# A change to a kernel

A Trainium2 kernel in raw Bass for eight cores. Each change is traced through the code before it is run; then its result is given, and at the end why.

## The inputs

From the reference program:

~~~python
D_MODEL = 1024
BATCH = 8
SEQ = 2048
DEPTH = 1
PLE_DIM = 256
ROPE_THETA = 500000.0
EPS = 1e-6
NEG_INF = -1e30
MIX_WIDTH = D_MODEL
MLA_V_DIM = 64
MLA_NOPE_DIM = 64
MLA_ROPE_DIM = 32
MLA_QK_DIM = MLA_NOPE_DIM + MLA_ROPE_DIM
MLA_WIDTH = MIX_WIDTH // 2
MLA_HEADS = MLA_WIDTH // MLA_V_DIM
MLA_Q_RANK = 3 * D_MODEL // 8
MLA_KV_RANK = 4 * MLA_V_DIM
Q_BLOCK = 128
DIL_HEAD_DIM = 64
DIL_WIDTH = MIX_WIDTH - MLA_WIDTH
DIL_HEADS = DIL_WIDTH // DIL_HEAD_DIM
DIL_ROT_DIM = DIL_HEAD_DIM // 4
DIL_PATTERNS = ((128, 1), (512, 4), (2048, 16))
IN_SPLITS = (MLA_Q_RANK, MLA_KV_RANK, MLA_ROPE_DIM, DIL_WIDTH, DIL_WIDTH, DIL_WIDTH)
IN_WIDTH = sum(IN_SPLITS)
PEER_KEYS = 128
PEER_EXPERTS = PEER_KEYS * PEER_KEYS
PEER_HEADS = 8
PEER_QDIM = 128
PEER_HALF = PEER_QDIM // 2
PEER_TOPK = 16
PEER_CHUNK = 128
def setup_inputs(seed: int = 0) -> dict:
    key = jax.random.key(seed)
    ks = jax.random.split(key, 24)
    f32 = jnp.float32
    def nrm(k, shape, scale):
        return jax.random.normal(k, shape, f32) * scale
    def gain(k, shape):
        return 1.0 + 0.01 * jax.random.normal(k, shape, f32)
    L = DEPTH
    return {
        "x": nrm(ks[0], (BATCH, SEQ, D_MODEL), 1.0),
        "p": nrm(ks[1], (DEPTH, BATCH, SEQ, PLE_DIM), 1.0),
        "g_mix": gain(ks[2], (L, D_MODEL)),
        "w_in": nrm(ks[3], (L, D_MODEL, IN_WIDTH), D_MODEL ** -0.5),
        "g_cq": gain(ks[4], (L, MLA_Q_RANK)),
        "w_uq": nrm(ks[5], (L, MLA_Q_RANK, MLA_HEADS * MLA_QK_DIM), MLA_Q_RANK ** -0.5),
        "g_ckv": gain(ks[6], (L, MLA_KV_RANK)),
        "w_ukv": nrm(ks[7], (L, MLA_KV_RANK, MLA_HEADS * (MLA_NOPE_DIM + MLA_V_DIM)), MLA_KV_RANK ** -0.5),
        "g_out_mla": gain(ks[8], (L, MLA_WIDTH)),
        "g_out_dil": gain(ks[9], (L, DIL_WIDTH)),
        "w_out": nrm(ks[10], (L, MIX_WIDTH, D_MODEL), MIX_WIDTH ** -0.5),
        "g_ffn": gain(ks[11], (L, D_MODEL)),
        "w_peer_q": nrm(ks[12], (L, D_MODEL, PEER_HEADS * PEER_QDIM), D_MODEL ** -0.5),
        "peer_keys1": nrm(ks[13], (L, PEER_KEYS, PEER_HALF), PEER_HALF ** -0.5),
        "peer_keys2": nrm(ks[14], (L, PEER_KEYS, PEER_HALF), PEER_HALF ** -0.5),
        "peer_u": nrm(ks[15], (L, PEER_EXPERTS, D_MODEL), D_MODEL ** -0.5),
        "peer_v": nrm(ks[16], (L, PEER_EXPERTS, D_MODEL), 0.5),
        "g_ple": gain(ks[17], (L, D_MODEL)),
        "w_ple_gate": nrm(ks[18], (L, D_MODEL, D_MODEL), D_MODEL ** -0.5),
        "w_ple_proj": nrm(ks[19], (L, PLE_DIM, D_MODEL), PLE_DIM ** -0.5),
        "g_final": gain(ks[20], (D_MODEL,)),
    }
~~~

## The kernel

This version passes the check below. Parts that the changes do not touch are left out, as marked.

~~~python
from contextlib import ExitStack
import numpy as np
import concourse.bass as bass
import concourse.mybir as mybir
from concourse.bass_utils import run_bass_kernel_spmd
F32 = mybir.dt.float32
BF16 = mybir.dt.bfloat16
I32 = mybir.dt.int32
U32 = mybir.dt.uint32
ALU = mybir.AluOpType
AF = mybir.ActivationFunctionType
AX = mybir.AxisListType
S = 2048
D = 1024
NT = 16
EPS = 1e-6
IN_W = 2208
NCORES = 8
MLA_SCALE = 96.0 ** -0.5
NEG = -1e30
TK = 19
IDX_STEP, GSUB_STEP, TRI_STEP = 9, 15, 18
NC = 65
NB = 4
PROJ = ((0, 384), (384, 672), (672, 1184), (1184, 1696), (1696, 2208))
UQ = ((0, 5), (5, 8))
class Sig:
    def __init__(self, sem, name, table, step):
        self.sem, self.name, self.table, self.step, self.n = sem, name, table, step, 0
    def then_inc(self, ins, key=None):
        ins.then_inc(self.sem, self.step)
        self.n += self.step
        if key is not None:
            self.table[self.name, key] = self.n
        return self.n
class Eng:
    def __init__(self, h):
        self.h, self.seen = h, {}
    def wait_ge(self, sig, key):
        self.wait_ge_n(sig, sig.table.get((sig.name, key), 1))
    def wait_ge_n(self, sig, value):
        if self.seen.get(sig.name, 0) < value:
            self.seen[sig.name] = value
            self.h.wait_ge(sig.sem, value)
class Banks:
    def __init__(self, name, tiles, table):
        self.name, self.tiles, self.table, self.n, self.held = name, tiles, table, 0, {}
    def take(self, key):
        k = self.n % len(self.tiles)
        self.n += 1
        before = self.held.get(k)
        self.held[k] = key
        self.table[self.name, key] = k
        return self.tiles[k], before
    def of(self, key):
        return self.tiles[self.table.get((self.name, key), 0)]
def build_pass(table):
# ... lines 58 to 60 left out
    def sig(name, step=1):
        if name not in sigs:
            sigs[name] = Sig(es.enter_context(nc.semaphore(name)), name, table, step)
        return sigs[name]
    def din(name, shape, dt=F32):
        return nc.dram_tensor(name, list(shape), dt, kind="ExternalInput").ap()
# ... lines 67 to 75 left out
    u_d = din("peer_u", [16384, D])
    v_d = din("peer_v", [16384, D])
    w_pg_d = din("w_ple_gate", [D, D])
    w_pp_d = din("w_ple_proj", [256, D])
    g_ffn_d = din("g_ffn", [D])
    g_fin_d = din("g_final", [D])
# ... lines 82 to 88 left out
    out_d = nc.dram_tensor("out", [S, D], F32, kind="ExternalOutput").ap()
    def scratch(name, shape, dt):
        return nc.dram_tensor(name, list(shape), dt, kind="Internal").ap()
    u16_d = scratch("u16", [16384, D], BF16)
    v16_d = scratch("v16", [16384, D], BF16)
# ... lines 94 to 101 left out
    arena = es.enter_context(nc.sbuf_tensor("s_arena", [128, 105700], BF16))
    def at(off, size, dt=BF16):
        v = arena[:, off // 2:(off + size) // 2]
        return v if dt == BF16 else v.bitcast(dt)
# ... lines 106 to 112 left out
    QT = at(44032, 32768).rearrange("p (h t) -> p h t", t=S)
    KT = at(76800, 32768).rearrange("p (h t) -> p h t", t=S)
# ... lines 115 to 156 left out
    KEPT = 3
# ... lines 158 to 167 left out
    def hk(off, dt):
        return at(off, 512, dt).rearrange("p (h k) -> p h k", h=8)
# ... lines 170 to 178 left out
    def scores_of(i):
        return kept[i] if i < KEPT else Sw[i % 2]
    XT = at(32768, 8192).rearrange("p (i c t) -> p i c t", i=4, c=8)
    def xn_of(i):
        return XT[:, i, :, :] if i < 4 else xnT[i % 2]
# ... lines 184 to 186 left out
    w_pg_sb = at(16384, 16384).rearrange("p (c n) -> p c n", n=D)
    gfin = at(159872, 4096, F32)
    w_pp_sb = at(163968, 4096).rearrange("p (c n) -> p c n", n=D)
# ... lines 190 to 199 left out
    psum = es.enter_context(nc.psum_tensor("p_all", [128, 4096], F32))
# ... lines 201 to 214 left out
    def b3(pt):
        return pt.rearrange("p (c t) -> p c t", t=128)
    def freed(use):
        kind, i = use[0], use[1:]
        return {
            "pj0": ("cnq", i), "pj1": ("krope", i), "pj2": ("qd", i), "pj3": ("kd", i), "pj4": ("vd", i),
            "cn": ("cnT", i), "uq0": ("q0", i), "uq1": ("q1", i), "ukv0": ("kn", i), "ukv1": ("vm", i),
            "qk": ("QKd", i), "q": ("QT", i), "k": ("KT", i), "ds": ("de", i),
            "s": ("pTe", i), "acc": ("o", i),
            "key": ("keysT", i), "gr": ("dg", i), "wo": ("h", i), "xn": ("xnT", i), "pq": ("qTp", i),
            "sc": ("Sw", i), "ix": ("idxT", i), "gm": ("stg", i), "a": ("ge", i), "y": ("y", i),
            "h3": ("h3T", i), "pt": ("pTt", i), "pg": ("gate", i), "pp": ("gp", i),
        }[kind]
    def wait_free(e, use):
        if use is not None:
            name, event = freed(use)
            e.wait_ge(sig(name), event)
    ATT = [(hd, qb) for hd in range(8) for qb in range(4)]
    PAIRS = [(hd, qb, kt) for hd, qb in ATT for kt in range(0, NT, 2)]
    def values(va, kt, hd):
        return va[:, kt, hd % 4, hd // 4 * 64:hd // 4 * 64 + 128]
    DHEADS = (0, 4, 1, 5, 2, 6, 3, 7)
    GROUPS = (("a", 0), ("a", 1), ("a", 2), ("a", 3), ("b", 0), ("b", 1), ("c", 0), ("b", 2), ("b", 3), ("c", 1))
    NG = 10
    WIDE = {"a": 16, "b": 4, "c": 1}
    NDG = NG * len(DHEADS)
    MASK_OF = {("a", 0): 0, ("a", 1): 256, ("a", 2): 256, ("a", 3): 512, ("b", 0): 1536, ("b", 1): 1536, ("b", 2): 1536,
# ... lines 242 to 278 left out
    def dealt(items, slots):
        out = {}
        for n, item in enumerate(items):
            out.setdefault(slots[n * len(slots) // len(items)], []).append(item)
        return out
    PRE = [(it, k) for it in range(NT + 2) for k in range(5)]
    pre_items = [x for j in range(5) for x in fill_items(j, j - 1 if j else None)]
    PRE_FILL = dealt(pre_items, range(17, len(PRE)))
    TICKS = []
    for gc in range(16 * NB):
# ... lines 289 to 296 left out
    FIRST = {a: n for n, (a, b) in enumerate(TICKS) if a is not None and a[0] % 16 == 0 and a[1] == 0}
    BEGIN = [FIRST[(16 * b, 0)] for b in range(NB)]
    FILL = {}
# ... lines 300 to 302 left out
    POST = {}
# ... lines 304 to 309 left out
    NTICKS = max(POST.values()) + 11
    def pset(i):
        return i % 4 if i >= 4 * (NB - 1) else 0
    def before_set(i):
        prior = [j for j in range(i) if pset(j) == pset(i)]
        return prior[-1] if prior else None
    def units(n):
        return TICKS[n] if n < len(TICKS) else (None, None)
    def hot_no(item):
        return item[1] * 16 + item[2]
    block = es.enter_context(nc.Block())
    def mixing_done(e):
        i = (NT - 1,)
        e.wait_ge(sig("Sw"), (NT - 1, 1, 1))
        e.wait_ge(sig("xnb"), i)
        for k in range(3):
            e.wait_ge(sig(f"hst{(NT - 3 + k) % 3}", 16), (NT - 3 + k,))
        for k in range(2):
            e.wait_ge(sig(f"xst{k}", 16), (NT - 2 + k,))
            e.wait_ge(sig(f"sst{k}", 16), (NT - 2 + k,))
    @block.sync
    def _(h):
# ... lines 332 to 336 left out
        def load_xt(i):
            if i >= 2:
                e.wait_ge(sig("rx"), (i - 2,))
            sig(f"x{i % 2}", 16).then_inc(h.dma_start(out=xt[i % 2], in_=x_d[i * 128:(i + 1) * 128, :]), (i,))
# ... lines 341 to 347 left out
        for i in range(NT):
# ... lines 349 to 351 left out
            sig(f"vst{i % 2}", 16).then_inc(h.dma_start(out=vd_d[i * 128:(i + 1) * 128, :], in_=vds[i % 2].rearrange("p c n -> p (c n)")), (i,))
        e.wait_ge(sig("pj"), ("ukv1", NT - 1))
        for k in range(2):
            e.wait_ge(sig(f"vst{k}", 16), (NT - 2 + k,))
# ... lines 356 to 361 left out
        for i in range(8):
# ... lines 363 to 373 left out
            sig(f"rdb{i % 2}", 16).then_inc(h.dma_start(out=rdb[f0:f0 + 64, :, :].rearrange("p r m -> p (r m)"),
                                                  in_=rd_d[i].rearrange("p n -> (p n)").partition_broadcast(64)), i)
        e.wait_ge(sig("dpv"), NDG - 1)
        e.wait_ge(sig("od"), 7)
        def load_u(q):
            if q >= 3:
                gc, k = divmod(q - 3, 4)
                e.wait_ge(sig("a"), (gc, 2 * k + 1))
            gc, k = divmod(q, 4)
            sig(f"u{q % 3}", 16).then_inc(h.dma_start(out=Ub[q % 3], in_=u16_v[gc % 16, :, 2 * k:2 * k + 2, :]), q)
        def load_v(gc, half):
            if half == 0 and gc >= 2:
                e.wait_ge(sig("yp"), (gc - 2, 7))
            sig(f"v{gc % 2}", 16).then_inc(h.dma_start(out=Vb[gc % 2][:, 4 * half:4 * half + 4, :],
                                                       in_=v16_v[gc % 16, :, 4 * half:4 * half + 4, :]), (gc, half))
        def load_g(gc):
            b, c = divmod(gc, 16)
            if gc >= 2:
                e.wait_ge(sig("W"), (gc - 2, 7))
            for i0, i1 in ((0, 3), (3, 4)) if gc == 0 else ((0, 4),):
                if c == 0:
                    for k in range(2):
                        e.wait_ge(sig(f"gst{k}", 16), 16 * b + 4 * i1 - 2 + k)
                src = g_d[4 * b + i0:4 * b + i1, :, :, 8 * c:8 * c + 8, :].rearrange("i q p e t -> p (i q) (e t)")
                sig(f"g{gc % 2}", 16).then_inc(h.dma_start(out=Gb[gc % 2][:, 4 * i0:4 * i1, :], in_=src), gc)
        def load_xT(b):
            e.wait_ge(sig("a"), (16 * b - 1, 7))
            sig("xT", 16).then_inc(h.dma_start(out=XT.rearrange("p i c t -> p i (c t)"),
                                               in_=xT_d[4 * b:4 * b + 4].rearrange("i p n -> p i n")), b)
        def load_h(b):
            if b >= 2:
                for t in range(4):
                    e.wait_ge(sig(f"out{t}", 16), 4 * (b - 2) + t)
            sig(f"hl{b % 2}", 16).then_inc(h.dma_start(
                out=Yacc[b % 2], in_=h_d[b * 512:(b + 1) * 512, :].rearrange("(i p) n -> p i n", p=128)), b)
        def load_x(i):
            if i >= 3:
                e.wait_ge(sig("xnb"), (i - 3,))
                e.wait_ge(sig(f"hst{i % 3}", 16), (i - 3,))
            sig(f"hx{i % 3}", 16).then_inc(h.dma_start(out=hx[i % 3], in_=x_d[i * 128:(i + 1) * 128, :]), (i,))
        sig("c_gffn", 16).then_inc(h.dma_start(out=gffn, in_=g_ffn_d.partition_broadcast(128)), 0)
        load_x(0)
        load_x(1)
        for it in range(NT + 2):
            if it + 2 < NT:
                load_x(it + 2)
            if it == 9:
                e.wait_ge_n(sig("ucast", 16), 512)
                for q in range(3):
                    load_u(q)
            if 2 + KEPT <= it:
                i = it - 2
                e.wait_ge(sig("Sw"), (i, 1, 1))
                sig(f"sst{i % 2}", 16).then_inc(h.dma_start(out=sc_d[i], in_=Sw[i % 2]), (i,))
            if 5 <= it <= NT:
                i = it - 1
                e.wait_ge(sig("xnT"), (i,))
                sig(f"xst{i % 2}", 16).then_inc(h.dma_start(out=xT_d[i], in_=xnT[i % 2].rearrange("p c t -> p (c t)")), (i,))
            if it < NT:
                e.wait_ge(sig("h"), (it, 1, 1))
                sig(f"hst{it % 3}", 16).then_inc(h.dma_start(out=h_d[it * 128:(it + 1) * 128, :], in_=hx[it % 3]), (it,))
        mixing_done(e)
        load_g(0)
        e.wait_ge_n(sig("vcast", 16), 512)
        load_v(0, 0)
        load_h(0)
        load_v(0, 1)
        for n in range(NTICKS):
            one, two = units(n)
            if one is not None:
                gc, k = one
                if k % 2 == 0 and gc * 4 + k // 2 >= 1 and gc * 4 + k // 2 + 2 < 64 * NB:
                    load_u(gc * 4 + k // 2 + 2)
                if k % 4 == 0 and gc:
                    load_v(gc, k // 4)
                if k == 2 and gc % 16 < 15:
                    load_g(gc + 1)
                if gc % 16 == 12 and k == 4 and gc // 16 + 1 < NB:
                    load_h(gc // 16 + 1)
            elif two is not None and two[1] == 0 and two[0] // 16 + 1 < NB:
                load_xT(two[0] // 16 + 1)
                load_g(two[0] + 1)
            for i, p0 in POST.items():
                if n == p0 - 3:
                    if before_set(i) is not None:
                        e.wait_ge(sig("pbf"), (before_set(i),))
                    sig(f"pl{i % 4}", 16).then_inc(h.dma_start(out=p_in[pset(i)], in_=p_d[i * 128:(i + 1) * 128, :]), i)
                if n == p0 + 10:
                    e.wait_ge(sig("fin"), (i,))
                    sig(f"out{i % 4}", 16).then_inc(h.dma_start(out=out_d[i * 128:(i + 1) * 128, :], in_=Yacc[i // 4 % 2][:, i % 4, :]), i)
        for i in range(NT):
            e.wait_ge(sig(f"out{i % 4}", 16), i)
    @block.gpsimd
    def _(h):
        e = Eng(h)
        sig("c_ident", 16).then_inc(h.dma_start(out=ident, in_=ident_d[:, :]), 0)
        sig("c_keys", 16).then_inc(h.dma_start(out=keys_bf, in_=keys_d[:, :]), 0)
        def load_xc(i):
            if i >= 4:
                e.wait_ge(sig("pj"), ("pj4", i - 4))
            sig(f"xc{i % 4}", 16).then_inc(h.dma_start(out=xT[i % 4], in_=xc_d[i]), (i,))
        load_xc(0)
        load_xc(1)
        load_xc(2)
        load_xc(3)
        sig("c_iota4", 16).then_inc(h.dma_start(out=iota4.rearrange("p i t -> p (i t)"), in_=iota4_d[:, :]), 0)
        casts = iter([(dst, src, slice(k * 512, (k + 1) * 512)) for dst, src in ((u16_d, u_d), (v16_d, v_d)) for k in range(32)])
        def cast():
            dst, src, rs = next(casts)
            done = sig("ucast", 16) if dst is u16_d else sig("vcast", 16)
            done.then_inc(h.dma_start(out=dst[rs, :], in_=src[rs, :]))
        for i in range(4, NT):
            load_xc(i)
            if i % 2:
                cast()
        cast()
        cast()
        e.wait_ge(sig("qk"), PAIRS[0])
        sig("c_mask", 16).then_inc(h.dma_start(out=dmask, in_=mask_d[:, :]), 0)
        for n in range(0, len(PAIRS), 12):
            e.wait_ge(sig("pv"), PAIRS[n])
            cast()
        e.wait_ge(sig("pv"), PAIRS[-1])
        for k in range(2):
            e.wait_ge(sig(f"vst{k}", 16), (NT - 2 + k,))
        for m in range(2):
            for a in range(2):
                rows = w_out_d[512 * m + 256 * a:512 * m + 256 * a + 256, :].rearrange("(c d) n -> d c n", d=64)
                sig("w_out", 16).then_inc(h.dma_start(out=w_out_sb[a * 64:(a + 1) * 64, 4 * m:4 * m + 4, :], in_=rows), 0)
        sig("w_pq", 16).then_inc(h.dma_start(out=w_pq_sb, in_=w_pq_d.rearrange("(c p) n -> p c n", p=128)), 0)
        for n in range(8, NDG, 8):
            e.wait_ge(sig("dpv"), n)
            cast()
        e.wait_ge(sig("dpv"), NDG - 1)
        e.wait_ge(sig("od"), 7)
        def load_s(j):
            e.wait_ge(sig("i12"), (j - 1,))
            e.wait_ge(sig(f"sst{j % 2}", 16), (j,))
            sig("sl", 16).then_inc(h.dma_start(out=Sr, in_=sc_d[j]), (j,))
        def fill(item):
            kind, j, s = item
            if kind == "top" and s == IDX_STEP and KEPT <= j + 1 < NT:
                load_s(j + 1)
            if kind == "hot" and s % 4 == 3:
                q = s // 4
                e.wait_ge(sig("stg"), (hot_no(item), 1))
                sig(f"gst{q % 2}", 16).then_inc(h.dma_start(out=g_d[j, q], in_=stg[q % 2]), 4 * j + q)
        for n in range(len(PRE)):
            it, k = PRE[n]
            if k == 0 and it >= 5:
                e.wait_ge(sig("h"), (it - 2, 1, 1))
                for _ in range(3 if it == 5 else 2 if it < 17 else 0):
                    cast()
            for item in PRE_FILL.get(n, ()):
                fill(item)
        mixing_done(e)
        sig("w_pg", 16).then_inc(h.dma_start(out=w_pg_sb, in_=w_pg_d.rearrange("(c p) n -> p c n", p=128)), 0)
        sig("w_pp", 16).then_inc(h.dma_start(out=w_pp_sb, in_=w_pp_d.rearrange("(c p) n -> p c n", p=128)), 0)
        sig("c_gfin", 16).then_inc(h.dma_start(out=gfin, in_=g_fin_d.partition_broadcast(128)), 0)
        for n in range(NTICKS):
            for item in FILL.get(n - 2, ()):
                fill(item)
    @block.tensor
    def _(h):
        e = Eng(h)
        def take(banks, use):
            tile, before = banks.take(use)
            wait_free(e, before)
            return tile
        e.wait_ge(sig("c_ident", 16), 0)
        e.wait_ge(sig("c_keys", 16), 0)
        pt = take(b_banks, ("key", 0))
        sig("tp").then_inc(h.transpose(out=pt[:, 0:128], in_=keys_bf, identity=ident), ("key", 0))
        for i in range(NT + 1):
            if i < NT:
                for g, (c0, c1) in enumerate(PROJ):
                    use = (f"pj{g}", i)
                    pt = take(f_banks, use)
                    e.wait_ge(sig(f"xc{i % 4}", 16), (i,))
                    for c in range(8):
                        e.wait_ge(sig("ws"), ("in", g, c))
                        ins = h.matmul(pt[:, 0:c1 - c0], lhsT=xT[i % 4][:, c, :], rhs=w_in_sb[:, c, c0:c1], start=c == 0, stop=c == 7)
                    sig("pj").then_inc(ins, use)
                pt = b3(take(b_banks, ("cn", i)))
                e.wait_ge(sig("cnq"), (i,))
                e.wait_ge(sig("cnkv"), (i,))
                for c in range(5):
                    ins = h.transpose(out=pt[:, c, :], in_=cn_bf[:, c * 128:(c + 1) * 128], identity=ident)
                sig("tp").then_inc(ins, ("cn", i))
            if i:
                p = i - 1
                pt = b3(take(b_banks, ("qk", p)))
                e.wait_ge(sig("qd"), (p,))
                e.wait_ge(sig("kd"), (p,))
                e.wait_ge(sig("kdn"), (p,))
                for c in range(8):
                    src = qd_bf[p % 2] if c < 4 else kd_bf[p % 2]
                    ins = h.transpose(out=pt[:, c, :], in_=src[:, c % 4 * 128:(c % 4 + 1) * 128], identity=ident)
                sig("tp").then_inc(ins, ("qk", p))
                pt = b3(take(b_banks, ("q", p)))
                e.wait_ge(sig("qn1"), (p,))
                e.wait_ge(sig("q1"), (p,))
                for c in range(8):
                    ins = h.transpose(out=pt[0:96, c, :], in_=q_bf[:, c, :], identity=ident)
                sig("tp").then_inc(ins, ("q", p))
                pt = b3(take(b_banks, ("k", p)))
# ... lines 580 to 583 left out
            if i < NT:
                for g, (h0, h1) in enumerate(UQ):
                    pt = take(f_banks, (f"uq{g}", i))
                    e.wait_ge(sig("cnT"), (i,))
                    for c in range(3):
                        e.wait_ge(sig("ws"), ("uq", c))
                        ins = h.matmul(pt[:, 0:(h1 - h0) * 96], lhsT=cnT[:, c, :], rhs=w_uq_sb[:, c, h0 * 96:h1 * 96], start=c == 0, stop=c == 2)
                    sig("pj").then_inc(ins, (f"uq{g}", i))
                for g in range(2):
                    pt = take(f_banks, (f"ukv{g}", i))
                    for c in range(2):
                        e.wait_ge(sig("ws"), ("ukv", c))
                        ins = h.matmul(pt[:, :], lhsT=cnT[:, 3 + c, :], rhs=w_ukv_sb[:, c, g * 512:(g + 1) * 512], start=c == 0, stop=c == 1)
                    sig("pj").then_inc(ins, (f"ukv{g}", i))
        for name in ("QT", "KT", "QKd", "vd", "vm"):
            e.wait_ge(sig(name), (NT - 1,))
        def scores(u):
            hd, qb, kt = u
            sp = take(s_banks, ("s",) + u)
            for m in range(2):
                ins = h.matmul(sp[:, m * 512:(m + 1) * 512], lhsT=KT[0:96, hd, (kt + m) * 128:(kt + m + 1) * 128],
                               rhs=QT[0:96, hd, qb * 512:(qb + 1) * 512], start=True, stop=True)
            sig("qk").then_inc(ins, u)
        def weighted(n, u):
            hd, qb, kt = u
            if kt == 0:
                take(a_banks, ("acc", hd, qb))
            acc = a_banks.of(("acc", hd, qb))
            e.wait_ge(sig("pTe"), u)
            for m in range(2):
                ins = h.matmul(acc, lhsT=values(Vm, kt + m, hd), rhs=pTs[n % 4][:, m * 512:(m + 1) * 512],
                               start=kt + m == 0, stop=kt + m == NT - 1)
            sig("pv").then_inc(ins, u)
        scores(PAIRS[0])
        scores(PAIRS[1])
        for n, u in enumerate(PAIRS):
            if n + 2 < len(PAIRS):
                scores(PAIRS[n + 2])
            weighted(n, u)
        e.wait_ge(sig("pTe"), PAIRS[-1])
        def dscores(n):
            hd = DHEADS[n // NG]
            e.wait_ge(sig("qz"), n // NG)
            sp = take(d_banks, ("ds", n))
            for keys, queries, col, width, tile, parts in members(GROUPS[n % NG]):
                ins = h.matmul(sp[:, col:col + width], lhsT=KdT[:, hd % 4, keys], rhs=Qz[hd // 4].rearrange("p (r k) -> p r k", r=16)[:, queries[0], queries[1]],
                               start=True, stop=True)
            sig("dqk").then_inc(ins, n)
# ... lines 632 to 664 left out
        dscores(1)
        for n in range(NDG):
            if n + 2 < NDG:
                dscores(n + 2)
            dweighted(n)
        e.wait_ge(sig("de"), (NDG - 1,))
        e.wait_ge(sig("od"), 7)
        def eight(banks, use, src, ready, key, halves=False):
            pt = take(banks, use)
            pt = b3(pt.bitcast(BF16) if halves else pt)
            e.wait_ge(ready, key)
            for c in range(8):
                ins = h.transpose(out=pt[:, c, :], in_=src[:, c * 128:(c + 1) * 128], identity=ident)
            sig("tp").then_inc(ins, use)
        def mixing(it, k):
            if k == 0 and 2 <= it:
                i = it - 2
                e.wait_ge(sig("keysT"), (0,))
                for g4 in range(2):
                    both = [take(m_banks, ("sc", i, g4, hf)) for hf in range(2)]
                    e.wait_ge(sig("qTp"), (i, g4))
                    for hl in range(4):
                        hd = g4 * 4 + hl
                        for hf in range(2):
# ... lines 689 to 691 left out
                            if hl == 3:
                                sig("mm").then_inc(ins, ("sc", i, g4, hf))
            if k == 0 and it < NT:
                pt = take(mt_banks, ("gr", it))
                for m in range(2):
                    for c in range(4):
                        o = oT[m][:, c, it * 128:(it + 1) * 128]
                        ins = h.matmul(pt[:, m * 128:(m + 1) * 128], lhsT=o, rhs=o, start=c == 0, stop=c == 3)
                sig("mm").then_inc(ins, ("gr", it))
            if k == 2 and 1 <= it <= NT:
                eight(mt_banks, ("xn", it - 1), xnb[(it - 1) % 2], sig("xnb"), (it - 1,), halves=True)
            if k == 1 and it < NT:
                e.wait_ge(sig("ws"), ("out", 7))
                for m in range(2):
                    for cg in range(2):
                        pt = take(m_banks, ("wo", it, m, cg))
                        for c in range(4):
                            ins = h.matmul(pt, lhsT=oT[m][:, c, it * 128:(it + 1) * 128],
                                           rhs=w_out_sb[:, 4 * m + c, cg * 512:(cg + 1) * 512], start=c == 0, stop=c == 3)
                        sig("mm").then_inc(ins, ("wo", it, m, cg))
            if k == 3 and 1 <= it <= NT:
                i = it - 1
                e.wait_ge(sig("w_pq", 16), 0)
                for g4 in range(2):
                    pt = b3(take(m_banks, ("pq", i, g4)))
                    e.wait_ge(sig("xnT"), (i,))
                    for hl in range(4):
                        hd = g4 * 4 + hl
                        for c in range(8):
                            ins = h.matmul(pt[:, hl, :], lhsT=w_pq_sb[:, c, hd * 128:(hd + 1) * 128], rhs=xn_of(i)[:, c, :],
                                           start=hl == 0 and c == 0, stop=hl == 3 and c == 7)
                    sig("mm").then_inc(ins, ("pq", i, g4))
        def fill(item):
            kind, j, s = item
            if kind == "top" and s == TRI_STEP:
                pt = b3(take(t_banks, ("ix", j)).bitcast(BF16))
                e.wait_ge(sig("tri"), (j,))
                for a in range(3):
                    ins = h.transpose(out=pt[:, a, :], in_=tri[:, a, :], identity=ident)
                sig("tp").then_inc(ins, ("ix", j))
            if kind == "hot":
                n = hot_no(item)
                e.wait_ge(sig("hot"), n)
                for m in range(2):
                    pt = b3(take(g_banks, ("gm", n, m)))
                    for t in range(4):
                        ins = h.matmul(pt[:, t, :], lhsT=hotB[n % 2][:, m, :, t], rhs=hotA[n % 2][:, m, :, t], start=True, stop=True)
                    sig("gm").then_inc(ins, (n, m))
        for n, (it, k) in enumerate(PRE):
# ... lines 741 to 746 left out
        def first(gc, k):
            q = 4 * gc + k // 2
            pt = take(e_banks, ("a", gc, k))
            if gc < 16:
                e.wait_ge(sig("xnT"), (3,))
            else:
                e.wait_ge(sig("xT", 16), gc // 16)
            e.wait_ge(sig(f"u{q % 3}", 16), q)
            for c in range(8):
                ins = h.matmul(pt, lhsT=Ub[q % 3][:, k % 2, c * 128:(c + 1) * 128], rhs=XT[:, :, c, :], start=c == 0, stop=c == 7)
            sig("a").then_inc(ins, (gc, k))
        def second(gc, k):
            t, cg = divmod(k, 2)
            pt = take(y_banks, ("y", gc, k))
            e.wait_ge(sig(f"v{gc % 2}", 16), (gc, 1))
            e.wait_ge(sig("W"), (gc, 7))
            for c in range(8):
                ins = h.matmul(pt, lhsT=Wb[gc % 2][:, c, t * 128:(t + 1) * 128], rhs=Vb[gc % 2][:, c, cg * 512:(cg + 1) * 512],
                               start=c == 0, stop=c == 7)
            sig("yp").then_inc(ins, (gc, k))
        def finish(n):
            for i, p0 in POST.items():
# ... lines 769 to 777 left out
                if n in (p0 + 4, p0 + 6):
# ... lines 779 to 783 left out
                    for c in range(8):
                        ins = h.matmul(pt, lhsT=p_hT[s][:, c, :], rhs=w_pg_sb[:, c, cs], start=c == 0, stop=c == 7)
                    sig("mm").then_inc(ins, ("pg", i, cg))
                    pt = take(z, ("pp", i, cg))
                    e.wait_ge(sig("pTt"), (i,))
                    e.wait_ge(sig("w_pp", 16), 0)
                    for c in range(2):
                        ins = h.matmul(pt, lhsT=p_T[s][:, c, :], rhs=w_pp_sb[:, c, cs], start=c == 0, stop=c == 1)
                    sig("mm").then_inc(ins, ("pp", i, cg))
        for n in range(NTICKS):
            one, two = units(n)
# ... lines 795 to 806 left out
    def _(h):
        e = Eng(h)
        def act(out, in_, func, **kw):
            return h.activation(out=out, in_=in_, func=func, **kw)
        own = sig("act_seq")
        def rms(src, n, k, done, key, ready, ready_key, out=junk):
            e.wait_ge(ready, ready_key)
            e.wait_ge_n(own, own.then_inc(act(out[:, 0:n], src, AF.Square, scale=n ** -0.5, accum_out=st[:, k:k + 1])))
            done.then_inc(act(st[:, k:k + 1], st[:, k:k + 1], AF.Sqrt, bias=EPS), key)
        def latent(i, name, width, col, out):
            pt = f_banks.of((name, i))
            e.wait_ge(sig("pj"), (name, i))
            e.wait_ge_n(own, own.then_inc(act(junk[:, 0:width], pt[:, 0:width], AF.Square, scale=width ** -0.5, accum_out=st[:, col:col + 1])))
            e.wait_ge(sig("e2"), (i,))
            out.then_inc(act(st[:, col:col + 1], st[:, col:col + 1], AF.Sqrt, bias=st[:, 68 + i % 2:69 + i % 2]), (i,))
        def root_x(i):
            if i >= 2:
                e.wait_ge(sig("e2"), (i - 2,))
            rms(xt[i % 2], D, 64 + i % 2, sig("rx"), (i,), sig(f"x{i % 2}", 16), (i,))
        root_x(0)
        for i in range(NT + 1):
            t, p = (i,), i - 1
            if i < NT:
# ... lines 830 to 837 left out
                for g, dst, done in ((2, qd_bf[i % 2], sig("qdn")), (3, kd_bf[i % 2], sig("kdn"))):
                    e.wait_ge(sig("pj"), (f"pj{g}", i))
                    if i >= 2:
                        e.wait_ge(sig("tp"), ("qk", i - 2))
                    done.then_inc(act(dst.rearrange("p (c a d) -> p a c d", a=2, d=64)[:, :, :, 16:64],
                                      f_banks.of((f"pj{g}", i)).rearrange("p (a c d) -> p a c d", a=2, d=64)[:, :, :, 16:64],
                                      AF.Identity, scale=st[:, 66 + i % 2:67 + i % 2]), t)
                e.wait_ge(sig("pj"), ("pj4", i))
                if i >= 2:
                    e.wait_ge(sig(f"vst{i % 2}", 16), (i - 2,))
# ... lines 848 to 851 left out
                if i:
                    e.wait_ge(sig("pj"), ("ukv1", p))
                sig("cnT").then_inc(act(cnT, b3(b_banks.of(("cn", i)))[:, 0:5, :], AF.Identity), t)
            if i:
# ... lines 856 to 862 left out
            if i < NT:
                for g, (h0, h1) in enumerate(UQ):
                    e.wait_ge(sig("pj"), (f"uq{g}", i))
                    if i:
                        e.wait_ge(sig("tp"), ("q", p))
                    sig(f"qn{g}").then_inc(act(q_bf[:, h0:h1, 0:64],
                                               f_banks.of((f"uq{g}", i))[:, 0:(h1 - h0) * 96].rearrange("p (h d) -> p h d", d=96)[:, :, 0:64],
                                               AF.Identity), t)
                e.wait_ge(sig("pj"), ("ukv0", i))
                if i >= 2:
                    e.wait_ge(sig("tp"), ("k", i - 2))
                sig("kn").then_inc(act(k_bf[i % 2][:, :, 0:64], f_banks.of(("ukv0", i)).rearrange("p (h d) -> p h d", d=64), AF.Identity), t)
        for n, u in enumerate(PAIRS):
            e.wait_ge(sig("qk"), u)
            if n >= 4:
                e.wait_ge(sig("pv"), PAIRS[n - 4])
            sig("pTe").then_inc(act(pTs[n % 4], s_banks.of(("s",) + u), AF.Exp, scale=MLA_SCALE), u)
        for n in range(NDG):
# ... lines 881 to 884 left out
            else:
                e.wait_ge(sig("pv"), PAIRS[len(PAIRS) - 4 + n])
            sig("de").then_inc(act(pTs[n % 4], d_banks.of(("ds", n)), AF.Exp, scale=0.125), (n,))
            if 4 <= g < 8:
# ... lines 889 to 895 left out
        def mixing(it, k):
            if k == 0 and 2 <= it:
# ... lines 898 to 900 left out
                for g4 in range(2):
                    for hf in range(2):
                        j0 = hf * 8 + g4 * 4
                        e.wait_ge(sig("mm"), ("sc", i, g4, hf))
                        sig("Sw").then_inc(act(scores_of(i)[:, j0 * 128:(j0 + 4) * 128], m_banks.of(("sc", i, g4, hf)), AF.Identity), (i, g4, hf))
            if k == 1 and it < NT:
# ... lines 907 to 909 left out
            if k == 2 and 1 <= it <= NT:
                i = it - 1
                e.wait_ge(sig("tp"), ("xn", i))
                if i >= 6:
                    e.wait_ge(sig("mm"), ("pq", i - 2, 1))
                    e.wait_ge(sig(f"xst{i % 2}", 16), (i - 2,))
                sig("xnT").then_inc(act(xn_of(i), b3(mt_banks.of(("xn", i)).bitcast(BF16)), AF.Identity), (i,))
            if k == 3 and 1 <= it <= NT:
                i = it - 1
                for g4 in range(2):
                    e.wait_ge(sig("mm"), ("pq", i, g4))
                    if i >= 2:
                        e.wait_ge(sig("mm"), ("sc", i - 2, g4, 1))
                    sig("qTp").then_inc(act(qTp[i % 2][:, g4 * 4:(g4 + 1) * 4, :], b3(m_banks.of(("pq", i, g4))), AF.Identity), (i, g4))
            if k == 4 and it < NT:
                if it >= 2:
# ... lines 926 to 929 left out
        def fill(item):
            kind, j, s = item
            if kind == "top" and s == GSUB_STEP:
                e.wait_ge(sig("gsub"), (j,))
                sig("gtanh").then_inc(act(gat, gat, AF.Tanh, scale=0.5), (j,))
            if kind == "top" and s == TRI_STEP:
                e.wait_ge(sig("tp"), ("ix", j))
                if j:
                    e.wait_ge(sig("hot"), 16 * (j - 1) + 15)
                sig("idxT").then_inc(act(idxT, b3(t_banks.of(("ix", j)).bitcast(BF16))[:, 0:3, :], AF.Identity), (j,))
            if kind == "hot":
                n = hot_no(item)
                q, g = s // 4, s % 4
                if g == 0 and 4 * j + q >= 2:
                    e.wait_ge(sig(f"gst{q % 2}", 16), 4 * j + q - 2)
                for m in range(2):
                    e.wait_ge(sig("gm"), (n, m))
                    t0 = g * 8 + m * 4
                    sig("stg").then_inc(act(stg[q % 2][:, :, t0:t0 + 4], b3(g_banks.of(("gm", n, m))).rearrange("p t i -> p i t"), AF.Identity), (n, m))
        for n, (it, k) in enumerate(PRE):
# ... lines 950 to 954 left out
        def finish(n):
            for i, p0 in POST.items():
# ... lines 957 to 968 left out
                if n == p0 + 3:
                    e.wait_ge(sig("tp"), ("pt", i))
                    if was is not None:
                        e.wait_ge(sig("mm"), ("pp", was, 1))
                    sig("pTt").then_inc(act(p_T[s], b3(z.of(("pt", i)).bitcast(BF16))[:, 0:2, :], AF.Identity), (i,))
                if n in (p0 + 4, p0 + 6):
                    cg = (n - p0 - 4) // 2
                    e.wait_ge(sig("mm"), ("pg", i, cg))
                    if cg:
                        e.wait_ge(sig("hg"), (i, 0))
# ... lines 979 to 997 left out
    def _(h):
        e = Eng(h)
        own = sig("dve_seq")
        def ts_(out, in0, s1, op0):
            return h.tensor_scalar(out=out, in0=in0, scalar1=s1, scalar2=None, op0=op0)
        def tt(out, in0, in1, op):
            return h.tensor_tensor(out=out, in0=in0, in1=in1, op=op)
        def rstd(k, ready, key, n=1):
            e.wait_ge(ready, key)
            e.wait_ge_n(own, own.then_inc(h.reciprocal(out=st[:, k:k + n], in_=st[:, k:k + n])))
# ... lines 1008 to 1013 left out
        def stats(i):
            k = i % 2
            rx, r = st[:, 64 + k:65 + k], st[:, 66 + k:67 + k]
            e.wait_ge(sig("rx"), (i,))
            if i >= 2:
                e.wait_ge(sig("vd"), (i - 2,))
            own.then_inc(h.tensor_scalar(out=st[:, 68 + k:69 + k], in0=rx, scalar1=rx, scalar2=EPS, op0=ALU.mult, op1=ALU.mult))
            e.wait_ge_n(own, own.then_inc(h.reciprocal(out=r, in_=rx)))
            own.then_inc(ts_(krt, ropem[:, i, :, :], r, ALU.mult))
            sig("e2").then_inc(ts_(drt, roped[:, i, :, :], r, ALU.mult), (i,))
        def rotate(x, half, cs, sn, n, before):
            t0, t1 = rt[0][:, 0:n, 0:2 * half], rt[1][:, 0:n, 0:2 * half]
            if before is not None:
                e.wait_ge(*before)
            own.then_inc(tt(t0, x, cs, ALU.mult))
            own.then_inc(tt(t1[:, :, 0:half], x[:, :, half:2 * half], sn[:, :, 0:half], ALU.mult))
            e.wait_ge_n(own, own.then_inc(tt(t1[:, :, half:2 * half], x[:, :, 0:half], sn[:, :, half:2 * half], ALU.mult)))
            return t0, t1
# ... lines 1032 to 1044 left out
        for i in range(NT + 1):
            t, p = (i,), i - 1
            if i < NT:
# ... lines 1048 to 1059 left out
                for g, dst, done, first, before in ((2, qd_bf[i % 2], sig("qd"), sig("qdn"), sig("krope")),
# ... lines 1061 to 1063 left out
                    t0, t1 = rotate(pv[:, :, 0:16], 8, drt[:, 0, :].unsqueeze(1).to_broadcast([128, 8, 16]),
                                    drt[:, 1, :].unsqueeze(1).to_broadcast([128, 8, 16]), 8, (before, t))
                    done.then_inc(tt(dst.rearrange("p (c a d) -> p a c d", a=2, d=64)[:, :, :, 0:16],
                                     t0.rearrange("p (a c) d -> p a c d", a=2), t1.rearrange("p (a c) d -> p a c d", a=2), ALU.add), t)
            if i + 1 < NT:
# ... lines 1069 to 1072 left out
            if i < NT:
                for g, (h0, h1) in enumerate(UQ):
# ... lines 1075 to 1080 left out
                    sig(f"q{g}").then_inc(tt(q_bf[:, h0:h1, 64:96], t0, t1, ALU.add), t)
                e.wait_ge(sig("pj"), ("ukv1", i))
                sig("vm").then_inc(h.tensor_copy(out=Vm[:, i, :, :].rearrange("p c (g d) -> p g c d", d=64)[:, 0:3:2, :, :],
                                                 in_=f_banks.of(("ukv1", i)).rearrange("p (g c d) -> p g c d", g=2, d=64)), t)
# ... lines 1085 to 1093 left out
        def alone(i):
            hd = DHEADS[i]
            f = slice(hd // 4 * 64, hd // 4 * 64 + 64)
            if i >= 2:
                e.wait_ge(sig("dqk"), NG * (i - 1) - 1)
            sig("qz").then_inc(h.tensor_copy(out=Qz[hd // 4][f, :], in_=QdT[f, hd % 4, :]), i)
# ... lines 1100 to 1104 left out
        def add_patterns(i, q):
            e.wait_ge(sig("dpv"), NG * i + (6 if q < 2 else 9))
            e.wait_ge(sig("da"), (i, 3))
            o = Or[i % 2][:, q, :]
            sig("dy").then_inc(tt(o, o, psum[:, 2048 + 512 * q:2560 + 512 * q], ALU.add), (i, q))
        def invert(i):
            e.wait_ge(sig("dn", 16), i)
            sig("rds").then_inc(h.reciprocal(out=rds[i % 2], in_=rds[i % 2]), i)
        def divide(i):
            hd = DHEADS[i]
            f = slice(hd // 4 * 64, hd // 4 * 64 + 64)
            e.wait_ge(sig(f"rdb{i % 2}", 16), i)
            e.wait_ge(sig("dy"), (i, 3))
            sig("od").then_inc(tt(oT[1][f, hd % 4, :].rearrange("p (m r) -> p r m", r=4), Or[i % 2][f, :, :], rdb[f, :, :], ALU.mult), i)
# ... lines 1119 to 1147 left out
        def mixing(it, k):
            if k == 1 and it < NT:
                c0 = 8 + it % 2 * 4
                e.wait_ge(sig("mm"), ("gr", it))
                pt = mt_banks.of(("gr", it))
                for m in range(2):
# ... lines 1154 to 1166 left out
            if k == 2 and it < NT:
# ... lines 1168 to 1170 left out
                for m in range(2):
                    for cg in range(2):
                        cs = slice(cg * 512, (cg + 1) * 512)
                        e.wait_ge(sig("mm"), ("wo", it, m, cg))
                        if m:
                            e.wait_ge(sig("h"), (it, 0, cg))
                        sig("h").then_inc(h.scalar_tensor_tensor(out=hx[it % 3][:, cs], in0=m_banks.of(("wo", it, m, cg)), scalar=st[:, c0 + m:c0 + m + 1],
                                                                 in1=hx[it % 3][:, cs], op0=ALU.mult, op1=ALU.add), (it, m, cg))
        iob = iota16.unsqueeze(2).to_broadcast([128, 16, 8])
# ... lines 1180 to 1280 left out
            def tokens(a):
                return idxT[:, a, ts8].rearrange("p (m t) -> p m t", m=2).unsqueeze(2).to_broadcast([128, 2, 128, 4])
# ... lines 1283 to 1291 left out
        def fill(item):
            kind, j, s = item
            if kind == "top":
                if s == 0:
                    choosing[j] = choose(j)
                next(choosing[j])
            else:
                spread(j, s)
        for n, (it, k) in enumerate(PRE):
# ... lines 1301 to 1303 left out
        def weigh(gc, k):
            n = 8 * gc + k
            e.wait_ge(sig(f"g{gc % 2}", 16), gc)
            e.wait_ge(sig("ge"), (gc, k))
            if gc >= 2:
                e.wait_ge(sig("yp"), (gc - 2, 7))
            sig("W").then_inc(tt(Wb[gc % 2][:, k, :].rearrange("p (q t) -> p q t", t=32), ge[n % 3].rearrange("p (q t) -> p q t", t=32),
                                 Gb[gc % 2][:, :, k * 32:(k + 1) * 32], ALU.mult), (gc, k))
        def add_up(gc, k):
            b = gc // 16
            t, cg = divmod(k, 2)
            acc = Yacc[b % 2][:, t, cg * 512:(cg + 1) * 512]
            if gc % 16 == 0:
                e.wait_ge(sig(f"hl{b % 2}", 16), b)
            else:
                e.wait_ge(sig("y"), (gc - 1, k))
            e.wait_ge(sig("yp"), (gc, k))
            sig("y").then_inc(tt(acc, acc, y_banks.of(("y", gc, k)), ALU.add), (gc, k))
        def finish(n):
            for i, p0 in POST.items():
# ... lines 1324 to 1334 left out
                if n in (p0 + 5, p0 + 7):
                    cg = (n - p0 - 5) // 2
                    cs = slice(cg * 512, (cg + 1) * 512)
                    e.wait_ge(sig("gate"), (i, cg))
                    e.wait_ge(sig("mm"), ("pp", i, cg))
                    sig("gp").then_inc(h.scalar_tensor_tensor(out=p_gate[s], in0=p_gate[s], scalar=1.0, in1=z.of(("pp", i, cg)), op0=ALU.add, op1=ALU.mult), (i, cg))
                    e.wait_ge(sig("gp"), (i, cg))
                    sig("hg").then_inc(h.scalar_tensor_tensor(out=y[:, cs], in0=p_gate[s], scalar=0.5, in1=y[:, cs], op0=ALU.mult, op1=ALU.add), (i, cg))
                if n == p0 + 9:
                    rstd(col + 1, sig("r4"), (i,))
                    e.wait_ge(sig("c_gfin", 16), 0)
                    sig("fin").then_inc(h.scalar_tensor_tensor(out=y, in0=y, scalar=st[:, col + 1:col + 2], in1=gfin, op0=ALU.mult, op1=ALU.mult), (i,))
        for n in range(NTICKS):
            one, two = units(n)
# ... lines 1349 to 1357 left out
            if 24 <= n < 32:
                c = n - 24
                e.wait_ge(sig("w_pg", 16), 0)
                sig("ws").then_inc(ts_(w_pg_sb[:, c, :], w_pg_sb[:, c, :], gcols[:, 21 + c:22 + c], ALU.mult), ("pg", c))
            finish(n)
    es.close()
    return nc
def build_program():
    table = {}
    build_pass(table)
    return build_pass(table)
def _constants():
    ident = np.eye(128, dtype=np.float32)
    t = np.arange(S, dtype=np.float32)
    def tables(rot):
        inv = (np.float32(500000.0) ** (-np.arange(0, rot, 2, dtype=np.float32) / np.float32(rot))).astype(np.float32)
        ang = (t[:, None] * inv[None, :]).astype(np.float32)
        return np.cos(ang).astype(np.float32), np.sin(ang).astype(np.float32)
    cm, sm = tables(32)
    cd, sd = tables(16)
    def rotations(c, s):
        both = np.stack([np.concatenate([c, c], axis=1), np.concatenate([-s, s], axis=1)], axis=1)
        return both.reshape(NT, 128, 2, -1).transpose(1, 0, 2, 3).copy()
    ropem, roped = rotations(cm, sm), rotations(cd, sd)
    p = np.arange(128)[:, None]
    def window(f, off):
        return np.abs(f.reshape(1, -1) - off - p) <= 64
# ... lines 1385 to 1388 left out
    iota4 = np.tile(np.repeat(np.arange(128, dtype=np.float32), 4)[None, :], (128, 1))
    iota16 = np.tile(np.arange(16, dtype=np.float32)[None, :], (128, 1))
# ... lines 1391 to 1393 left out
    def f(a):
        return np.ascontiguousarray(np.asarray(a, dtype=np.float32))
    def col(g, n):
        return f(g).reshape(n, 128).T
    def by_row(w, n):
        return f(w).reshape(n, 128, -1).transpose(1, 0, 2)
    def pairs(g):
        return f(g).reshape(2, 4, 64).transpose(0, 2, 1).reshape(128, 4)
# ... lines 1402 to 1426 left out
~~~

## The check

Each version is built for the chip and then run in the instruction-level simulator with its race detector on. The run must end, and the outputs must be finite and agree with the reference within bounds. A version can fail by a data race, a semaphore race, a deadlock, NaN or inf, wrong values, a read of memory that it has not written, or a refusal by the build. The simulator fills memory that was never written with NaN and refuses most reads of bytes that still belong to an earlier tile.

## Change 1, to the kernel above

~~~diff
--- before.py
+++ after.py
@@ -418,7 +418,7 @@
             if it + 2 < NT:
                 load_x(it + 2)
             if it == 9:
-                e.wait_ge_n(sig("ucast", 16), 512)
+                e.wait_ge_n(sig("ucast", 16), 1024)
                 for q in range(3):
                     load_u(q)
             if 2 + KEPT <= it:
@@ -434,20 +434,19 @@
                 sig(f"hst{it % 3}", 16).then_inc(h.dma_start(out=h_d[it * 128:(it + 1) * 128, :], in_=hx[it % 3]), (it,))
         mixing_done(e)
         load_g(0)
-        e.wait_ge_n(sig("vcast", 16), 512)
-        load_v(0, 0)
-        load_h(0)
-        load_v(0, 1)
+        e.wait_ge_n(sig("vcast", 16), 1024)
         for n in range(NTICKS):
             one, two = units(n)
             if one is not None:
                 gc, k = one
                 if k % 2 == 0 and gc * 4 + k // 2 >= 1 and gc * 4 + k // 2 + 2 < 64 * NB:
                     load_u(gc * 4 + k // 2 + 2)
-                if k % 4 == 0 and gc:
+                if k % 4 == 0:
                     load_v(gc, k // 4)
                 if k == 2 and gc % 16 < 15:
                     load_g(gc + 1)
+                if gc == 0 and k == 5:
+                    load_h(0)
                 if gc % 16 == 12 and k == 4 and gc // 16 + 1 < NB:
                     load_h(gc // 16 + 1)
             elif two is not None and two[1] == 0 and two[0] // 16 + 1 < NB:
@@ -477,20 +476,20 @@
         load_xc(2)
         load_xc(3)
         sig("c_iota4", 16).then_inc(h.dma_start(out=iota4.rearrange("p i t -> p (i t)"), in_=iota4_d[:, :]), 0)
-        casts = iter([(dst, src, slice(k * 512, (k + 1) * 512)) for dst, src in ((u16_d, u_d), (v16_d, v_d)) for k in range(32)])
+        casts = iter([(dst, src, slice(k * 256, (k + 1) * 256)) for dst, src in ((u16_d, u_d), (v16_d, v_d)) for k in range(64)])
         def cast():
             dst, src, rs = next(casts)
             done = sig("ucast", 16) if dst is u16_d else sig("vcast", 16)
             done.then_inc(h.dma_start(out=dst[rs, :], in_=src[rs, :]))
-        for i in range(4, NT):
-            load_xc(i)
-            if i % 2:
-                cast()
-        cast()
-        cast()
+        for i in range(4, NT + 4):
+            if i < NT:
+                load_xc(i)
+            e.wait_ge(sig("pj"), ("pj4", i - 4))
+            cast()
         e.wait_ge(sig("qk"), PAIRS[0])
         sig("c_mask", 16).then_inc(h.dma_start(out=dmask, in_=mask_d[:, :]), 0)
-        for n in range(0, len(PAIRS), 12):
+        cast()
+        for n in range(0, len(PAIRS), 6):
             e.wait_ge(sig("pv"), PAIRS[n])
             cast()
         e.wait_ge(sig("pv"), PAIRS[-1])
@@ -501,7 +500,7 @@
                 rows = w_out_d[512 * m + 256 * a:512 * m + 256 * a + 256, :].rearrange("(c d) n -> d c n", d=64)
                 sig("w_out", 16).then_inc(h.dma_start(out=w_out_sb[a * 64:(a + 1) * 64, 4 * m:4 * m + 4, :], in_=rows), 0)
         sig("w_pq", 16).then_inc(h.dma_start(out=w_pq_sb, in_=w_pq_d.rearrange("(c p) n -> p c n", p=128)), 0)
-        for n in range(8, NDG, 8):
+        for n in range(2, NDG, 4):
             e.wait_ge(sig("dpv"), n)
             cast()
         e.wait_ge(sig("dpv"), NDG - 1)
@@ -520,17 +519,24 @@
                 sig(f"gst{q % 2}", 16).then_inc(h.dma_start(out=g_d[j, q], in_=stg[q % 2]), 4 * j + q)
         for n in range(len(PRE)):
             it, k = PRE[n]
-            if k == 0 and it >= 5:
-                e.wait_ge(sig("h"), (it - 2, 1, 1))
-                for _ in range(3 if it == 5 else 2 if it < 17 else 0):
-                    cast()
+            if k == 0 and it < NT:
+                e.wait_ge(sig("mm"), ("gr", it))
+                cast()
+            if k == 1 and it < NT:
+                e.wait_ge(sig("mm"), ("wo", it, 1, 1))
+                cast()
+            if k == 3 and 1 <= it <= NT:
+                e.wait_ge(sig("mm"), ("pq", it - 1, 1))
+                cast()
             for item in PRE_FILL.get(n, ()):
                 fill(item)
         mixing_done(e)
-        sig("w_pg", 16).then_inc(h.dma_start(out=w_pg_sb, in_=w_pg_d.rearrange("(c p) n -> p c n", p=128)), 0)
-        sig("w_pp", 16).then_inc(h.dma_start(out=w_pp_sb, in_=w_pp_d.rearrange("(c p) n -> p c n", p=128)), 0)
-        sig("c_gfin", 16).then_inc(h.dma_start(out=gfin, in_=g_fin_d.partition_broadcast(128)), 0)
         for n in range(NTICKS):
+            if n == 40:
+                e.wait_ge(sig("a"), (4, 7))
+                sig("w_pg", 16).then_inc(h.dma_start(out=w_pg_sb, in_=w_pg_d.rearrange("(c p) n -> p c n", p=128)), 0)
+                sig("w_pp", 16).then_inc(h.dma_start(out=w_pp_sb, in_=w_pp_d.rearrange("(c p) n -> p c n", p=128)), 0)
+                sig("c_gfin", 16).then_inc(h.dma_start(out=gfin, in_=g_fin_d.partition_broadcast(128)), 0)
             for item in FILL.get(n - 2, ()):
                 fill(item)
     @block.tensor
~~~

### Trace

1. The hunks in order.
 - Sync, `it == 9`: the `ucast` threshold goes from 512 to 1024, before `load_u(0..2)`.
 - Sync, after `mixing_done`: the `vcast` threshold goes to 1024. The early `load_v(0, 0)`, `load_h(0)` and `load_v(0, 1)` go; `load_v` for gc 0 now happens in the tick loop at k = 0 and 4, and `load_h(0)` at k = 5. Buffers Vb[0], Yacc[0]; semaphores v0, hl0.
 - GpSimd: the casts become 64 pieces of 256 rows per table instead of 32 of 512.
 - GpSimd: the projection loop issues one cast per trip, i = 4..19, behind a `pj` wait. The attention stride goes 12 to 6 with one extra cast, and the dilated loop becomes `range(2, NDG, 4)`.
 - GpSimd, PRE: casts behind `mm` waits at k = 0, 1, 3.
 - GpSimd: loads of w_pg_sb, w_pp_sb and gfin move from before the tick loop to `n == 40`, behind `a` (4, 7).

2. Cast count. `casts` holds 64 + 64 = 128 items. The projection loop gives 16, the mask line 1. ATT has 32 entries and PAIRS 32 x 8 = 256, so `range(0, 256, 6)` gives 43; running total 60. NDG = 10 x 8 = 80, so `range(2, 80, 4)` is 2, 6, ..., 78, which is 20; total 80. PRE gives 16 at k = 0, 16 at k = 1 and 16 at k = 3 (it = 1..16), so 48; total 128. `next(casts)` never runs dry, and each semaphore ends at 64 x 16 = 1024.

3. Do the two thresholds hold back anything that must feed them? The 64th u cast is the fourth of the dilated loop, at dpv 14, well before PRE. Sync waits for 1024 at it = 9. A partial count cannot meet it, because 1024 is the grand total; the Trainium skill's warning about two DMAs in flight sharing one semaphore is therefore answered for these waits. The last v cast follows `mm` ("pq", 15, 1), which PE issues at it = 16, k = 3, with no need of anything Sync does after `mixing_done`. Both thresholds close.

4. Do the new wait keys exist? `("pj4", i - 4)` for i = 4..19 gives 0..15, incremented through `sig("pj").then_inc(ins, use)` with g = 4. `("gr", it)`, `("wo", it, 1, 1)` and `("pq", it - 1, 1)` are all keys given to `sig("mm")` by PE. The names match. The value 1024 is no larger than existing ones: u0 counts about 86 x 16 = 1376.

5. The casts as operands: DRAM to DRAM, fp32 to bf16, issued from GpSimd, the queue that the Trainium skill says a casting DMA needs. 256 rows are half the earlier piece, so fewer descriptors each. The slices [256k, 256k + 256) for k = 0..63 cover 16384 rows.

6. Delayed loads of V and H. `load_v(0, 0)` at tick k = 0 and `load_v(0, 1)` at k = 4 still come after `mixing_done` and the vcast wait on the same engine. `second` waits for `(gc, 1)`, the full count of both halves. `load_h(0)` at gc 0, k = 5 has no wait for b < 2, but `mixing_done` precedes it, and `add_up(0, k)` waits for hl0. These later starts only shrink the overlap with earlier users. No reader is left without its wait.

7. The moved w_pg load. Who reads w_pg_sb, and when? In the vector block:
 `if 24 <= n < 32: ... e.wait_ge(sig("w_pg", 16), 0)`, followed by the in-place scale of `w_pg_sb[:, c, :]`. That code is outside every hunk. So the vector queue stops at its tick 24 until w_pg reaches 16. The increment is now issued only after
 `if n == 40: e.wait_ge(sig("a"), (4, 7))`.
 Question: can PE reach a(4, 7) while the vector engine stands at tick 24?

8. Vector progress at that point. `units(n)` yields at most one first-unit per tick, and `weigh(gc, k)` is one first-unit. The lines that call it, and those building TICKS, are left out; but with at most one unit per tick, ticks 0..24 name at most 25 units, (0, 0) to (3, 0). So W stops at about unit 24, where a unit's number is 8 * gc + k.

9. PE's needs for a(4, 7), which is unit 39. `first` calls `take(e_banks, ("a", gc, k))`, and `freed` maps "a" to `("ge", i)`: the bank's previous holder must have gone through ACT. The output is 512 fp32 columns (4 x 128), one whole 2 KiB bank; PSUM has 8 banks per partition, so e_banks has at most 8 tiles. Unit 39 thus needs ge of unit 31 or a later one. ge is a ring of three: `weigh` reads `ge[n % 3]`. Writing unit 31 overwrites unit 28, whose reader is W(28). ACT's wait for it is in a left-out part, but without that wait the passing code would overwrite ge while it is read.

10. W(28) lies beyond the at most 25 units that the vector queue has processed before tick 24's wait. The chain: vector tick 24 waits for w_pg; GpSimd issues w_pg after a(4, 7); a(4, 7) needs ge(31) or later; ge(31) needs W(28); W(28) stands behind tick 24 on the vector queue. That is a cycle with no way out.

11. A second path as a test: `second(3, k)` waits for `W` (3, 7), unit 31, and it is interleaved with the first-units of gc 4 if second trails by one chunk (the tick list itself is left out). That also stops PE before a(4, 7). The verdict does not need this path.

12. Could the vector wait already be satisfied? sig w_pg is incremented nowhere else; the old load before the loop was removed and only the n == 40 one remains. In the second build pass the key 0 gives 16. The wait is real and starts from zero. On GpSimd the `if n == 40` stands before that trip's fills, so no other route issues the load earlier.

13. The other moved loads: w_pp and c_gfin are read only in `finish` (POST ticks are left out), so they would merely arrive late. Their destinations (163968, 159872) are written later than before and are not what stops the run.

14. Weighing. The casts, thresholds and V/H loads close. The w_pg move creates a circular wait between the vector queue, ACT, PE and GpSimd, on every schedule, early in the first expert block. No race was found in the printed lines that precedes it. The forecast is a run that stops making progress near tick 24 and ends as a deadlock.

Verdict before the run: it deadlocks (chance of passing: 3 in 100).

### Result

The version deadlocked.

~~~text
DeadlockException: Deadlock detected!
simulate(): machine quiescent with 5 timeline(s) still parked — deadlock:
  Core 0: PL waits for ACT, ACT waits for PE, PE waits for DVE, DVE waits for PL.
  Core 0: PL is stuck at I-1586 (EventSemaphore, just before kernel.py:519): stg (Sem188) is 154 and must be >= 160. ACT I-23140 (Activation, kernel.py:816) would add 1, but comes 1 instruction after I-23139, where ACT is stuck; 357 more instructions would add to it.
  Core 0: ACT is stuck at I-23139 (EventSemaphore, just before kernel.py:816): gm (Sem223) is 154 and must be >= 155. PE I-8931 (Matmult, kernel.py:744) would add 1, but comes 5 instructions after I-8926, where PE is stuck; 357 more instructions would add to it.
  Core 0: PE is stuck at I-8926 (EventSemaphore, just before kernel.py:744): hot (Sem222) is 77 and must be >= 78. DVE I-28995 (TensorTensor, kernel.py:1010) would add 1, but comes 9 instructions after I-28986, where DVE is stuck; 178 more instructions would add to it.
  Core 0: DVE is stuck at I-28986 (EventSemaphore, just before kernel.py:1008): w_pg (Sem191) is 0 and must be >= 16. PL I-1589 (DMACopy, kernel.py:537) would add 16, but comes 3 instructions after I-1586, where PL is stuck.
  Core 0: SP is stuck at I-373 (EventSemaphore, just before kernel.py:383): a (Sem158) is 27 and must be >= 28. PE I-8954 (Matmult, kernel.py:762) would add 1, but comes 28 instructions after I-8926, where PE is stuck; 484 more instructions would add to it.
~~~

## Trying a fix

Steps 7 and 10 found the fault: DVE's `w_pg` wait at tick 24 (0, needs 16) precedes GpSimd's `n == 40` load. The ring closes earlier than traced, through `hot` 78, `gm` 155 and `stg` 160. Moving the scale past the load keeps the deferral.

~~~diff
--- before.py
+++ after.py
@@ -1362,6 +1362,6 @@
             if one is not None and one[1] != 7:
                 weigh(*one)
-            if 24 <= n < 32:
-                c = n - 24
+            if 48 <= n < 56:
+                c = n - 48
                 e.wait_ge(sig("w_pg", 16), 0)
                 sig("ws").then_inc(ts_(w_pg_sb[:, c, :], w_pg_sb[:, c, :], gcols[:, 21 + c:22 + c], ALU.mult), ("pg", c))
~~~

DVE now passes ticks 24 to 47 without `w_pg`, giving ACT and PE the `hot` and `W` results that GpSimd's fills and `a` (4, 7) need. All eight slices are still scaled, with the same `ws` keys, likely well before the first `finish`, since a block has 128 first units. The left-out tick lags, the `gst` waits behind `n == 40` and the left-out PE wait for `ws` are the remaining risk, judged small. Chance of passing: 87 in 100.

The patched version passed the check.

The pass confirms that the ring ran through DVE's tick 24 wait, with the `(4, 7)` wait and the three deferred loads kept; it was not run on a chip. The patch cures the fault and adds no wait. It gives up only the earlier place of the eight `w_pg_sb` scalings. That the scaling still precedes its readers, and the tick lags, were judged from left-out lines; the check passed with them.

## Why change 1 failed

The deciding rule comes from the order of each engine's queue and the message: a load may stand behind a wait only if that wait can be met while the load's consumer is stopped at its own wait for the load. Before the change, the `w_pg` load preceded the tick loop on GpSimd, so none of that loop's fills stood in front of it. The Trainium skill makes VectorE strict FIFO and lists unsatisfiable semaphore waits as a cause of hangs, so a chip would hang too (not run).

The trace in hindsight. The forecast was right. Steps 7 and 12 decided it: tick 24 of the vector queue waits for a load that only trip 40 of GpSimd issues, and nothing else increments `w_pg`. The reported loop has a different middle, through `stg`, `gm` and `hot`: GpSimd stopped in a fill of an earlier trip, which step 12 passed over by looking only at "that trip's fills".

The route of steps 8 to 10 through `a` (4, 7) was not what stopped this run; it rested on left-out lines, ACT's wait for `ge` and the calls of `weigh`, of which the patch's diff prints one. Step 11 rested on the unprinted tick list.

The failing run stopped before its `(4, 7)` wait. The patched version keeps that wait and passes it with the vector queue free until tick 48. That shows the wait can be met there. The messages show that it could not be met with the vector queue stopped at tick 24: PE stands at `hot` 78, which only the vector queue can raise, while `a` is 27 and (4, 7) needs 40. So the ring would close at the `(4, 7)` wait even without the fill that stopped GpSimd first. Whether the path of steps 8 to 10 or that of step 11 would also have closed it is not settled by either run.

To carry over. When a load is moved into a later loop trip of one engine, find the trip at which its consumer waits for it, then check that every wait ahead of the load on the issuing queue, earlier trips' fills included, can be met while the consumer stands there.
